# A change to a kernel

A Trainium2 kernel in raw Bass. Each change is traced through the code before it is run; then its result is given, and at the end why.

## The inputs

From the reference program:

~~~python
D_MODEL = 1024
BATCH = 1
SEQ = 512
DEPTH = 2
GRID_W = 64
CTX_LEN = 256
N_HEADS_TOTAL = 16
HEAD_DIM = D_MODEL // N_HEADS_TOTAL
N_HEADS_A = 4
N_KV_A = 2
N_HEADS_B = 4
DIFF_DIM = HEAD_DIM // 2
N_HEADS_C = 4
N_KV_C = 2
N_HEADS_D = 4
MIX_WIDTH = (N_HEADS_A + N_HEADS_B + N_HEADS_C + N_HEADS_D) * HEAD_DIM
Q_BLOCK = 128
WINDOW = 128
NA_ROWS = 8
NA_COLS = 16
ROPE_BASE = 10000.0
N_EXPERTS = 16
D_EXPERT = 1024
CAPACITY_FACTOR = 2
EPS = 1e-6
NEG_INF = -1e30
PROJ_WIDTHS = (
    N_HEADS_A * HEAD_DIM, N_KV_A * HEAD_DIM, N_KV_A * HEAD_DIM,
    N_HEADS_B * HEAD_DIM, N_HEADS_B * HEAD_DIM, N_HEADS_B * HEAD_DIM,
    N_HEADS_C * HEAD_DIM, N_KV_C * HEAD_DIM, N_KV_C * HEAD_DIM,
    N_HEADS_D * HEAD_DIM, N_HEADS_D * HEAD_DIM, N_HEADS_D * HEAD_DIM,
)
PROJ_DIM = sum(PROJ_WIDTHS)
SPLIT_POINTS = tuple(int(s) for s in np.cumsum(PROJ_WIDTHS)[:-1])
kernel_name = 'hybrid_dit_parallel_heads_ec_moe'
_drawn_inputs = setup_inputs
def setup_inputs(seed: int = 0) -> dict:
    key = jax.random.key(seed)
    ks = jax.random.split(key, 26)
    f32 = jnp.float32
    nrm = lambda k, shape, s: jax.random.normal(k, shape, f32) * s
    return {
        'x': nrm(ks[0], (BATCH, SEQ, D_MODEL), 1.0),
        'c': nrm(ks[1], (BATCH, D_MODEL), 1.0),
        'ctx': nrm(ks[2], (BATCH, CTX_LEN, D_MODEL), 1.0),
        'c_ctx': nrm(ks[3], (D_MODEL,), 1.0),
        'w_ada': nrm(ks[4], (DEPTH, D_MODEL, 6 * D_MODEL), 0.5 * D_MODEL ** -0.5),
        'b_ada': nrm(ks[5], (DEPTH, 6 * D_MODEL), 0.02),
        'g_pre_mix': 1.0 + nrm(ks[6], (DEPTH, D_MODEL), 0.05),
        'g_post_mix': 1.0 + nrm(ks[7], (DEPTH, D_MODEL), 0.05),
        'g_pre_ffn': 1.0 + nrm(ks[8], (DEPTH, D_MODEL), 0.05),
        'g_post_ffn': 1.0 + nrm(ks[9], (DEPTH, D_MODEL), 0.05),
        'w_in': nrm(ks[10], (DEPTH, D_MODEL, PROJ_DIM), D_MODEL ** -0.5),
        'w_out': nrm(ks[11], (DEPTH, MIX_WIDTH, D_MODEL), MIX_WIDTH ** -0.5),
        'q_gain_a': 1.0 + nrm(ks[12], (DEPTH, HEAD_DIM), 0.05),
        'k_gain_a': 1.0 + nrm(ks[13], (DEPTH, HEAD_DIM), 0.05),
        'lam_q1': nrm(ks[14], (DEPTH, DIFF_DIM), 0.1),
        'lam_k1': nrm(ks[15], (DEPTH, DIFF_DIM), 0.1),
        'lam_q2': nrm(ks[16], (DEPTH, DIFF_DIM), 0.1),
        'lam_k2': nrm(ks[17], (DEPTH, DIFF_DIM), 0.1),
        'subln_gain_b': 1.0 + nrm(ks[18], (DEPTH, HEAD_DIM), 0.05),
        'sink_c': nrm(ks[19], (DEPTH, N_HEADS_C), 0.5),
        'rpb_d': nrm(ks[20], (DEPTH, N_HEADS_D, 2 * NA_ROWS - 1, 2 * NA_COLS - 1), 0.5),
        'w_router': nrm(ks[21], (DEPTH, D_MODEL, N_EXPERTS), D_MODEL ** -0.5),
        'w_gate': nrm(ks[22], (DEPTH, N_EXPERTS, D_MODEL, D_EXPERT), D_MODEL ** -0.5),
        'w_up': nrm(ks[23], (DEPTH, N_EXPERTS, D_MODEL, D_EXPERT), D_MODEL ** -0.5),
        'w_down': nrm(ks[24], (DEPTH, N_EXPERTS, D_EXPERT, D_MODEL), D_EXPERT ** -0.5),
    }
def setup_inputs(seed=0):
    import zlib
    import numpy as np
    out = dict(_drawn_inputs(seed))
    spreads = {}
    factors = {'q_gain_a': 4.196, 'k_gain_a': 5.514, 'sink_c': 8.0}
    for name, (base, spread) in spreads.items():
        noise = np.random.default_rng([zlib.crc32(name.encode()), seed]).standard_normal(out[name].shape)
        drawn = base * np.exp(spread * noise) if base else spread * noise
        out[name] = jnp.asarray(drawn.astype(out[name].dtype))
    for name, factor in factors.items():
        out[name] = (out[name] * factor).astype(out[name].dtype)
    return out
~~~

## The kernel

This version passes the check below. Parts that the changes do not touch are left out, as marked.

~~~python
from contextlib import ExitStack
import math
import numpy as np
import concourse.bass as bass
from concourse import mybir
F32 = mybir.dt.float32
F32R = mybir.dt.float32r
U32 = mybir.dt.uint32
ALU = mybir.AluOpType
ACT = mybir.ActivationFunctionType
AX_X = mybir.AxisListType.X
P = 128
D = 1024
KC = D // P
SEQ, CTX = 512, 256
NT, NC = (SEQ + CTX) // P, CTX // P
DEPTH = 2
HD = 64
GRID_W = 64
PROJ = 2560
NE = 16
CAP_X, CAP_C = 2 * SEQ // NE, 2 * CTX // NE
EPS = 1e-6
NEG = -1e30
SCALE = HD ** -0.5
SCALE_B = (HD // 2) ** -0.5
INV_SCALE = 1.0 / SCALE
KiB = 256
GROUPS = [
    [("qa", 0, 256, 0), ("ka", 256, 128, 0), ("v", 384, 128, 0)],
    [("qb", 0, 256, 256), ("kb", 256, 256, 128)],
    [("v", 0, 256, 128), ("qc", 256, 256, 512)],
    [("kc", 0, 128, 384), ("v", 128, 128, 384), ("qd", 256, 256, 768)],
    [("kd", 0, 256, 512), ("v", 256, 256, 512)],
]
KV_SPAN = [(256, 512), (256, 512), (0, 256), (0, 256), (0, 512)]
def lam_init(l):
    return 0.8 - 0.6 * math.exp(-0.3 * l)
def rope_table():
    t = np.arange(SEQ)
    parts = []
    for dim in (HD, HD // 2):
        n = dim // 4
        inv = (np.float32(10000.0) ** (-np.arange(n, dtype=np.float32) / np.float32(n))).astype(np.float32)
        rows = (t // GRID_W).astype(np.float32)
        cols = (t % GRID_W).astype(np.float32)
        ang = np.concatenate([rows[:, None] * inv, cols[:, None] * inv], axis=-1).astype(np.float32)
        cos, sin = np.cos(ang), np.sin(ang)
        parts += [np.repeat(cos, 2, axis=1), np.stack([-sin, sin], axis=-1).reshape(SEQ, dim)]
    return np.concatenate(parts, axis=1).astype(np.float32)
def attention_plan():
    entries, scores, values, steps = [], [], [], []
    turned = 0
    def turn(l, t, x):
        nonlocal turned
        entries.append(dict(turn=True, l=l, t=t, mixer="ABCD"[x], x=x, no=turned, slot=len(entries),
                            before=len(scores)))
        turned += 1
        part.append(entries[-1])
    for l in range(DEPTH):
        part = []
        tiles = range(0 if l < DEPTH - 1 else NC, NT)
        order = [(t, x) for t in tiles for x in range(4)]
        turn(l, *order[0])
        for at, (t, x) in enumerate(order):
            i = t - NC
            mixer, no = "ABCD"[x], turned - 1
            for h in range(4):
                for c in range(2 if mixer == "B" else 1):
                    u = dict(turn=False, l=l, t=t, i=i, mixer=mixer, h=h, c=c, k=len(scores), slot=len(entries),
                             q=no)
                    if i < 0:
                        u["segs"], u["vt"] = [(0, 0, 256)], [0, 1]
                    elif mixer == "C":
                        first, n = max(i - 1, 0), 3 if 0 < i < NT - NC - 1 else 2
                        u["segs"] = [(0, 0, 256), (256, CTX + P * first, 256)]
                        if n == 3:
                            u["segs"].append((512, CTX + P * (first + 2), P))
                        u["vt"] = [0, 1] + [NC + first + j for j in range(n)]
                        u["left"] = i > 0
                        u["right"] = i < NT - NC - 1
                    else:
                        u["segs"], u["vt"] = [(0, 0, 512), (512, 512, 256)], list(range(NT))
                    u["nk"] = len(u["vt"]) * P
                    u["kv"] = (0, 2, 6, 8)[x] + (h // 2 if mixer in "AC" else h)
                    u["ocol"] = 256 * x + HD * h
                    scores.append(u)
                    entries.append(u)
                    part.append(u)
                    if mixer != "B" or c == 1:
                        u["m"] = len(values)
                        values.append(u)
                    if (h, c) == (1, 0) and at + 1 < len(order):
                        turn(l, *order[at + 1])
        steps.append(part)
    wide = diffs = 0
    for v in values:
        wide += v["nk"] > 512
        v["wide"] = wide
        diffs += v["mixer"] == "B"
        v["diffs"] = diffs
    out = []
    for l, part in enumerate(steps):
        rows = [dict(entry=u, turn=[], pv=[]) for u in part] + [dict(entry=None, turn=[], pv=[]) for _ in range(4)]
        base = part[0]["slot"]
        for v in values:
            if v["l"] == l:
                lag = 3 if v["mixer"] == "B" else 2
                rows[v["slot"] - base + lag]["turn"].append(v)
                rows[v["slot"] - base + lag + 1]["pv"].append(v)
        for no, row in enumerate(rows):
            row["no"] = no
        out.append(rows)
    return entries, scores, values, out
ENTRIES, SCORES, VALUES, STEPS = attention_plan()
TURNS = [e for e in ENTRIES if e["turn"]]
def _counts():
    raw_read, done = [], 0
    for l in range(DEPTH):
        for t in range(NT):
            for g in range(5):
                reads = not (g == 2 and l == DEPTH - 1 and t < NC)
                done += reads
                raw_read.append(done if reads else 0)
    p_last = []
    for u in SCORES:
        k = u["k"] - 4
        p_last.append(0 if k < 0 else min(v["m"] for v in VALUES if v["k"] >= k) + 1)
    sinks, done = [], 0
    for u in SCORES:
        done += u["mixer"] == "C"
        sinks.append(done)
    return raw_read, p_last, sinks
RAW_READ, P_LAST, SINKS = _counts()
ADA_ORDER = [q for i in range(8) for q in (8 + 2 * i, 9 + 2 * i, i)]
ROW_TILES = [(l, t) for l in range(DEPTH) for t in range(0 if l < DEPTH - 1 else NC, NT)]
LAYER_ROWS = [[n for n, (l, _) in enumerate(ROW_TILES) if l == k] for k in range(DEPTH)]
LAYER_SCORES = [[u["k"] for u in SCORES if u["l"] == k] for k in range(DEPTH)]
LAYER_VALUES = [[v["m"] for v in VALUES if v["l"] == k] for k in range(DEPTH)]
def hybrid_dit(nc, I, out, xn_dram, y_dram, rp_dram):
    with ExitStack() as ctx:
        def sb(name, shape, dt=F32):
            return ctx.enter_context(nc.sbuf_tensor(name, shape, dt))
        def sem(name):
            return ctx.enter_context(nc.semaphore(name))
        X = sb("X", [P, NT, D])
        ident = sb("ident", [P, P])
        ones = sb("ones", [P, P])
        bandL = sb("bandL", [P, P])
        bandR = sb("bandR", [P, P])
        colmask = sb("colmask", [P, GRID_W])
        rope = sb("rope", [P, NT - NC, 192])
        modcol = sb("modcol", [P, DEPTH, 48, 2])
        gcol = sb("gcol", [P, KC, 8])
        mscale = sb("mscale", [P, DEPTH, 2, 2, KC])
        gate = sb("gate", [P, DEPTH, 2, 2, KC])
        cT = sb("cT", [P, KC, 2])
        qkgain = sb("qkgain", [P, DEPTH, 2, HD])
        subgain = sb("subgain", [P, DEPTH, HD])
        sink8 = sb("sink8", [P, DEPTH, 4])
        nsink8 = sb("nsink8", [P, DEPTH, 4])
        lamv = sb("lamv", [P, DEPTH, 4, 32])
        lamp = sb("lamp", [P, DEPTH, 2, 32])
        lams = sb("lams", [P, DEPTH, 2])
        nlam = sb("nlam", [P, DEPTH])
        halfneg = sb("halfneg", [P, 8])
        st = sb("st", [P, 64])
        wr = sb("wr", [P, KC, NE])
        arena = sb("arena", [P, 170 * KiB])
        base = nc.lookup_mloc(arena).addr
        def at(kib, shape, parts=P, rounded=None):
            n = int(np.prod(shape))
            if rounded:
                v = nc.alloc_sbuf_tensor_at(rounded, [P, n], F32R, offset=base + int(kib * 1024))[0:parts, 0:n]
            else:
                v = arena[0:parts, int(kib * KiB):int(kib * KiB) + n]
            if len(shape) > 1:
                names = "abcd"[:len(shape)]
                v = v.rearrange(f"p ({' '.join(names)}) -> p {' '.join(names)}",
                                **{x: s for x, s in zip(names[1:], shape[1:])})
            return v
        ada_ring = [at(80 + 16 * s, [KC, 512]) for s in range(3)]
        ada_row = [at(128 + 2 * s, [512], parts=2) for s in range(4)]
        crow, crow2 = at(0, [D], parts=2), at(4, [D], parts=2)
        grow = at(8, [D], parts=8)
        win = [at(16 * g, [KC, 512]) for g in range(5)]
        Qrows = at(80, [NT, D])
        Krows = at(104, [NT, 768])
        V = at(122, [NT, 768])
        xn = at(140, [D])
        hT = [at(144 + 4 * s, [KC, P]) for s in range(2)]
        raw = [at(152 + 2 * s, [512]) for s in range(2)]
        tmp = [at(156, [384]), at(158, [256]), at(159, [256])]
        ada_piece = [at(160 + 4 * s, [4, 256]) for s in range(2)]
        ada_acc = [[at(100 + 2 * s + k, [256]) for k in range(2)] for s in range(2)]
        ada_bias = at(121, [P], parts=48)
        rpbT = at(0, [4, 14, GRID_W])
        Kst = at(14, [12, NT * P], rounded="Kst")
        Qst = [at(50 + 4 * s, [2, 4, P], rounded=f"Qst{s}") for s in range(2)]
        Qd_r = [at(58 + 4 * s, [2, 512], rounded=f"Qd{s}") for s in range(2)]
        Qd = [v.bitcast(F32) for v in Qd_r]
        Kd_r = [at(66 + 6 * s, [12, P], rounded=f"Kd{s}") for s in range(2)]
        Kd = [v.bitcast(F32) for v in Kd_r]
        wout = [at(x, [D]) for x in (104, 108, 112, 116, 66, 70, 74, 0)]
        Ost = Qrows
        Pb = [at(140 + 3 * s, [768]) for s in range(4)]
        PT = [at(152 + 3 * s, [768]) for s in range(2)]
        rp = at(169.5, [P], parts=60)
        OT = [at(140 + 4 * s, [KC, P]) for s in range(2)]
        junk = at(148, [D])
        upd = at(152, [D])
        diag = [at(152, [KC, P]), at(96, [KC, P])]
        GB = [at(160, [2, D]), at(104, [2, D])]
        RING = 6
        SLOT = (1, 2, 3, 0, 4, 5)
        unit = [at(16 * s, [4096]) for s in range(RING)]
        PIECES = 4
        w_hi, w_lo = ([at(96 + 8 * s + 4 * k, [2, 512], rounded=f"w_{'hl'[k]}{s}") for s in range(PIECES)] for k in range(2))
        xe = [at(128 + 4 * s, [D], parts=96) for s in range(2)]
        xeT = at(136, [KC, 96])
        xeT_hi, xeT_lo = ([at(139 + 6 * s + 3 * k, [KC, 96], rounded=f"xeT_{'hl'[k]}{s}") for s in range(2)] for k in range(2))
        hs = at(151, [D], parts=96)
        hsT = at(155, [KC, 96])
        sg = at(158, [2, 512], parts=96)
        ysc = [at(162 + 4 * s, [D], parts=96) for s in range(2)]
        affT = at(136, [NT * P], parts=NE)
        aff_rest = {0: at(139, [CTX], parts=NE), CTX: at(164, [SEQ], parts=NE)}
        fxn = [at(128 + 4 * s, [D]) for s in range(2)]
        fhT = [at(120 + 4 * s, [KC, P]) for s in range(2)]
        yrow = [at(128 + 4 * s, [D]) for s in range(2)]
        yupd = at(136, [D])
        zero = at(119, [512])
        vals = sb("vals", [NE, 96])
        idxu = sb("idxu", [NE, 96], U32)
        idxf = sb("idxf", [NE, 96])
        gT = sb("gT", [96, NE])
        idxT = sb("idxT", [96, NE + 1], U32)
        idc = sb("idc", [96, 4], U32)
        nmx = sb("nmx", [P, 8])
        sumx = sb("sumx", [P, 8])
        skx = sb("skx", [P, 8])
        rx = sb("rx", [P, 8])
        lg = sb("lg", [P, 2, NE])
        ps = ctx.enter_context(nc.psum_tensor("ps", [P, 8, 512], F32))
        def pb(b, n=1):
            return ps[:, b:b + n, :].rearrange("p b n -> p (b n)")
        s_in = sem("s_in")
        s_in2 = sem("s_in2")
        s_x = [sem("s_x0"), sem("s_x1")]
        s_const = sem("s_const")
        s_adaw = [sem(f"s_adaw{s}") for s in range(3)]
        s_csT = sem("s_csT")
        s_cs = sem("s_cs")
        s_adam = sem("s_adam")
        s_adab = [sem(f"s_adab{s}") for s in range(4)]
        s_adar = sem("s_adar")
        s_adat = sem("s_adat")
        s_mod = sem("s_mod")
        s_aw = [sem("s_aw0"), sem("s_aw1")]
        s_ap = sem("s_ap")
        s_ar = sem("s_ar")
        s_bl = sem("s_bl")
        s_zero = sem("s_zero")
        s_win = [sem(f"s_win{g}") for g in range(5)]
        s_ss = sem("s_ss")
        s_rs = sem("s_rs")
        s_xn = sem("s_xn")
        s_xt = sem("s_xt")
        s_ht = sem("s_ht")
        s_prj = sem("s_prj")
        s_raw = sem("s_raw")
        s_rawf = sem("s_rawf")
        s_hss = sem("s_hss")
        s_hrs = sem("s_hrs")
        s_kd = sem("s_kd")
        s_kt = sem("s_kt")
        s_kc = sem("s_kc")
        s_qh = sem("s_qh")
        s_ql = sem("s_ql")
        s_rpi = sem("s_rpi")
        s_rpz = sem("s_rpz")
        s_rpw = sem("s_rpw")
        s_rpl = sem("s_rpl")
        s_bias = sem("s_bias")
        s_wout = sem("s_wout")
        s_sc = sem("s_sc")
        s_mx = sem("s_mx")
        s_ex = sem("s_ex")
        s_sk = sem("s_sk")
        s_cb = sem("s_cb")
        s_tn = sem("s_tn")
        s_ta = sem("s_ta")
        s_tb = sem("s_tb")
        s_pv = sem("s_pv")
        s_o = sem("s_o")
        s_gd = sem("s_gd")
        s_gm = sem("s_gm")
        s_gb = sem("s_gb")
        s_bss = sem("s_bss")
        s_brs = sem("s_brs")
        s_on = sem("s_on")
        s_ot = sem("s_ot")
        s_oc = sem("s_oc")
        s_om = sem("s_om")
        s_oss = sem("s_oss")
        s_ors = sem("s_ors")
        s_xu = sem("s_xu")
        s_wr = sem("s_wr")
# ... lines 309 to 352 left out
        n_small = [0]
        def paired(q, mixer):
            d = HD // 2 if mixer == "B" else HD
            q = q.rearrange("p (h d) -> p h d", d=d)
            return (q.unsqueeze(2).broadcast_to([P, 256 // d, 2, d]),
                    lambda v: v.rearrange("p (h r d) -> p h r d", r=2, d=d))
        def kind(t):
            return 0 if t < NC else 1
        def first_tile(l):
            return 0 if l < DEPTH - 1 else NC
        N_CLEAR = sum(NT - first_tile(l) for l in range(DEPTH))
        @block.sync
        def _(sp):
            def small(dst, src):
                sp.dma_start(dst, src).then_inc(s_in, 16)
                n_small[0] += 1
# ... lines 369 to 372 left out
            def ada_load(n):
                if n >= 4:
                    sp.wait_ge(s_adat, n - 3)
                sp.dma_start(ada_row[n % 4], bass.AP(I["b_ada"].tensor, 512 * n, [[0, 2], [1, 512]])
                             ).then_inc(s_adab[n % 4], 16)
                if n >= 3:
                    sp.wait_ge(s_adam, n - 2)
                sp.dma_start(ada_ring[n % 3],
                             I["w_ada"][n // 12].rearrange("(c p) n -> p c n", p=P)[:, :, 512 * (n % 12):512 * (n % 12) + 512]
                             ).then_inc(s_adaw[n % 3], 16)
            def in2(dst, src):
                sp.dma_start(dst, src).then_inc(s_in2, 16)
# ... lines 385 to 417 left out
            for l in range(DEPTH):
# ... lines 419 to 440 left out
                def load_unit(e, part, slot):
                    if part < 4:
                        src = (wg, wu)[part % 2][e, :, :, 512 * (part // 2):512 * (part // 2) + 512]
                        dst = unit[slot].rearrange("p (c n) -> p c n", n=512)
                    else:
                        src = wd[e, :, 4 * (part - 4):4 * (part - 4) + 4, :]
                        dst = unit[slot].rearrange("p (c n) -> p c n", n=D)
                    sp.dma_start(dst, src).then_inc(s_w[slot], 16)
# ... lines 449 to 460 left out
                for e in range(NE):
                    E = NE * l + e
# ... lines 463 to 489 left out
        def _(pool):
            chain = [0]
            def link(ins):
                chain[0] += 1
                ins.then_inc(s_pch, 1)
                pool.wait_ge(s_pch, chain[0])
# ... lines 496 to 514 left out
            def inverse_root(dst, src, width, n_el, wait, done, value):
                pool.wait_ge(wait, value)
                link(pool.tensor_scalar(dst, src, 1.0 / width, EPS, ALU.mult, ALU.add))
                pool.tensor_tensor(dst, dst, halfneg[:, 0:n_el], ALU.pow).then_inc(done, 1)
            for l in range(DEPTH):
# ... lines 520 to 533 left out
                for e in TURNS:
                    if e["l"] != l:
                        continue
                    pool.wait_ge(s_qh, e["no"] + 1)
                    q, dup = paired(Qrows[:, e["t"], 256 * e["x"]:256 * e["x"] + 256], e["mixer"])
                    pool.tensor_tensor(dup(Qd_r[e["no"] % 2][:, 1]), q, dup(Qd[e["no"] % 2][:, 0]), ALU.subtract
                                       ).then_inc(s_ql, 1)
# ... lines 541 to 554 left out
                M = 96 if l < DEPTH - 1 else CAP_X
# ... lines 556 to 558 left out
                def gather(e):
                    E = NE * l + e
                    pool.tensor_copy(idc[0:M, e % 4:e % 4 + 1], idxT[0:M, e:e + 1]).then_inc(s_idc, 1)
                    pool.wait_ge(s_idc, E + 1)
                    if e >= 2:
                        pool.wait_ge(s_et, 2 * (E - 1))
                    pool.indirect_dma_start(out=xe[e % 2][0:M], out_offset=None, in_=xn_dram[l],
                                            in_offset=bass.IndirectOffsetOnAxis(idc[0:M, e % 4:e % 4 + 1], 0)
                                            ).then_inc(s_g[e % 2], 16)
                def split_xe(e):
                    E = NE * l + e
                    pool.wait_ge(s_ec, 2 * E + 2)
                    if e >= 2:
                        pool.wait_ge(s_pr, 16 * (E - 1))
                    full, hi, lo = xeT[:, :, 0:M], xeT_hi[e % 2][:, :, 0:M], xeT_lo[e % 2][:, :, 0:M]
                    link(pool.tensor_copy(hi, full))
                    pool.tensor_tensor(lo, full, hi.bitcast(F32), ALU.subtract).then_inc(s_xs, 1)
# ... lines 576 to 578 left out
                for e in range(NE):
                    E = NE * l + e
# ... lines 581 to 597 left out
        def _(pe):
# ... lines 599 to 607 left out
            def turn_piece(n):
                l, q = n // 12, n % 12
                pe.wait_ge(s_adar, n + 1)
                for j in range(4):
                    mm = pe.transpose(pb(4 + l)[:, 2 * (4 * q + j):2 * (4 * q + j) + 2],
                                      ada_row[n % 4][:, P * j:P * j + P], ident[0:2, 0:2])
                mm.then_inc(s_adat, 1)
            def turn_rows(n):
                pe.wait_ge(s_xn, n + 1)
                if n:
                    pe.wait_ge(s_ht, n)
                for c in range(KC):
                    mm = pe.transpose(pb(c // 4)[:, P * (c % 4):P * (c % 4) + P], xn[:, P * c:P * c + P], ident[:])
                mm.then_inc(s_xt, 1)
# ... lines 622 to 653 left out
            def gate_rows(s, banks):
                q = gate_no[0]
                pe.wait_ge(s_gd, q + 1)
                if q:
                    pe.wait_ge(s_gb, q)
                for h in range(2):
                    mm = pe.matmul(pb(banks[h]), ones[:], diag[s][:, 4 * h:4 * h + 4, :].rearrange("p c n -> p (c n)"),
                                   start=True, stop=True)
                mm.then_inc(s_gm, 1)
                gate_no[0] += 1
            for l in range(DEPTH):
                def only_kv(t):
                    return l == DEPTH - 1 and t < NC
                if l:
                    turn_rows(NT * l)
                for t in range(NT):
                    n = NT * l + t
                    pe.wait_ge(s_ht, n + 1)
                    for g in range(5):
                        G = 5 * n + g
# ... lines 674 to 697 left out
                for step in STEPS[l]:
                    u = step["entry"]
                    if u:
                        S = pb(2 * (u["slot"] % 2), 2)
# ... lines 702 to 709 left out
                    elif u:
                        r0, r1 = (HD * u["c"], HD * u["c"] + HD) if u["mixer"] == "B" else (0, P)
                        pe.wait_ge(s_ex, TURNS[u["q"]]["slot"] + 1)
                        for col, src, width in u["segs"]:
# ... lines 714 to 717 left out
                    for v in step["turn"]:
                        m, k = v["m"], v["k"]
                        if v["mixer"] == "B":
                            pe.wait_ge(s_cb, v["diffs"])
                        else:
                            pe.wait_ge(s_ex, v["slot"] + 1)
                        if m:
                            pe.wait_ge(s_ta, m)
                            pe.wait_ge(s_tb, v["wide"] - (v["nk"] > 512))
                        src = Pb[(k - 1) % 4] if v["mixer"] == "B" else Pb[k % 4]
                        for j in range(v["nk"] // P):
                            mm = pe.transpose(pb(4 + j // 4)[:, P * (j % 4):P * (j % 4) + P], src[:, P * j:P * j + P], ident[:])
# ... lines 730 to 742 left out
                def turn_out(n):
                    t = ROW_TILES[n][1]
                    pe.wait_ge(s_on, n + 1)
                    if n:
                        pe.wait_ge(s_oc, n)
                    for c in range(KC):
                        mm = pe.transpose(pb(c // 4)[:, P * (c % 4):P * (c % 4) + P], Ost[:, t, P * c:P * c + P], ident[:])
                    mm.then_inc(s_ot, 1)
                def turn_f(n):
                    pe.wait_ge(s_fxn, n + 1)
                    if n:
                        pe.wait_ge(s_lc, n)
                    for c in range(KC):
                        mm = pe.transpose(pb(6 + c // 4)[:, P * (c % 4):P * (c % 4) + P],
                                          fxn[n % 2][:, P * c:P * c + P], ident[:])
                    mm.then_inc(s_ft, 1)
                def logits(n):
                    pe.wait_ge(s_fh, n + 1)
                    pe.wait_ge(s_fv, n + 1)
                    for c in range(KC):
                        mm = pe.matmul(pb(6)[:, 0:NE], fhT[n % 2][:, c, :], wr[:, c, :],
                                       start=(c == 0), stop=(c == KC - 1))
                    mm.then_inc(s_lg, 1)
                def turn_aff(n):
                    pe.wait_ge(s_lp, n + 1)
                    pe.transpose(pb(7)[0:NE, 0:P], lg[:, n % 2, :], ident[:]).then_inc(s_lt, 1)
                def project(n, h):
                    if n >= 2:
                        pe.wait_ge(s_xu, n - 1)
                    pe.wait_ge(s_oc, n + 1)
                    for c in range(KC):
                        mm = pe.matmul(pb(2 + 2 * (n % 2) + h), OT[n % 2][:, c, :], wout[c][:, 512 * h:512 * h + 512],
                                       start=(c == 0), stop=(c == KC - 1))
                    if h == 1:
                        mm.then_inc(s_om, 1)
# ... lines 778 to 794 left out
                M = 96 if l < DEPTH - 1 else CAP_X
# ... lines 796 to 799 left out
                def turn_xe(e):
                    E = NE * l + e
                    pe.wait_ge(s_g[e % 2], 16 * (E // 2 + 1))
                    for half in range(2):
                        free = 2 * E if e == 0 else 2 * E - 3 + half
                        if free > 0:
                            pe.wait_ge(s_hsc, free)
                        for c in range(4 * half, 4 * half + 4):
                            mm = pe.transpose(pb(6 + half)[:, P * (c % 4):P * (c % 4) + M], xe[e % 2][0:M, P * c:P * c + P],
                                              ident[0:M, 0:M])
                        mm.then_inc(s_et, 1)
                def gate_up(e, half, part):
                    E = NE * l + e
# ... lines 813 to 826 left out
                def turn_hs(e, half):
                    E = NE * l + e
                    pe.wait_ge(s_hs, 2 * E + half + 1)
                    if e + 1 < NE:
                        pe.wait_ge(s_ec, 2 * (E + 1) + half + 1)
                    for c in range(4 * half, 4 * half + 4):
                        mm = pe.transpose(pb(6 + half)[:, P * (c % 4):P * (c % 4) + M], hs[0:M, P * c:P * c + P],
                                          ident[0:M, 0:M])
                    mm.then_inc(s_hst, 1)
                def down(e, half):
                    E = NE * l + e
                    pe.wait_ge(s_w[SLOT[4 + half]], 16 * (E + 1))
                    w = unit[SLOT[4 + half]].rearrange("p (c n) -> p c n", n=D)
                    pe.wait_ge(s_hsc, 2 * E + half + 1)
                    if half == 0 and E:
                        pe.wait_ge(s_yc, E)
                    for c in range(4):
                        for h in range(2):
                            mm = pe.matmul(pb(4 + h)[0:M, :], hsT[:, 4 * half + c, 0:M], w[:, c, 512 * h:512 * h + 512],
                                           start=(half == 0 and c == 0), stop=(half == 1 and c == 3))
                    mm.then_inc(s_wf, 1)
# ... lines 848 to 869 left out
        def _(act):
# ... lines 871 to 873 left out
            def gate_rows(s, banks):
                q = gate_no[0]
                act.wait_ge(s_gm, q + 1)
                for h in range(2):
                    ins = act.activation(GB[s][:, q % 2, 512 * h:512 * h + 512], pb(banks[h]), ACT.Copy)
                ins.then_inc(s_gb, 1)
                gate_no[0] += 1
            for l in range(DEPTH):
                rows = LAYER_ROWS[l]
                def square_rows(n):
                    t = n - NT * l
                    if n == NC:
                        act.wait_ge(s_x[1], 16)
                    if n:
                        act.wait_ge(s_rs, n)
                        act.wait_ge(s_xt, n)
                    act.activation(xn, X[:, t, :], ACT.Square, accum_out=st[:, 0:1]).then_inc(s_ss, 1)
                def modulate(n):
                    t = n - NT * l
                    act.wait_ge(s_xt, n + 1)
                    for c in range(KC):
                        ins = act.activation(hT[n % 2][:, c, :], pb(c // 4)[:, P * (c % 4):P * (c % 4) + P], ACT.Identity,
                                             scale=mscale[:, l, 0, kind(t), c:c + 1], bias=modcol[:, l, c, kind(t):kind(t) + 1])
                    ins.then_inc(s_ht, 1)
# ... lines 898 to 904 left out
                for t in range(NT):
                    n = NT * l + t
                    only_kv = l == DEPTH - 1 and t < NC
                    for g in range(5):
                        G = 5 * n + g
# ... lines 910 to 928 left out
                def high_parts(no):
                    e = TURNS[no]
                    q, dup = paired(Qrows[:, e["t"], 256 * e["x"]:256 * e["x"] + 256], e["mixer"])
                    if no >= 2:
                        act.wait_ge(s_sc, TURNS[no - 2]["slot"] + 1)
                    act.activation(dup(Qd_r[no % 2][:, 0]), q, ACT.Copy).then_inc(s_qh, 1)
# ... lines 935 to 945 left out
                for step in STEPS[l]:
# ... lines 947 to 953 left out
                    elif u:
# ... lines 955 to 959 left out
                        act.activation(Pb[k % 4][:, 0:u["nk"]], pb(2 * (u["slot"] % 2), 2)[:, 0:u["nk"]], ACT.Exp,
                                       bias=nmx[:, k % 8:k % 8 + 1], scale=SCALE_B if u["mixer"] == "B" else SCALE,
                                       accum_out=sumx[:, k % 8:k % 8 + 1]).then_inc(s_ex, 1)
                        if u["mixer"] == "C":
                            act.activation(skx[:, k % 8:k % 8 + 1], sink8[:, l, u["h"]:u["h"] + 1], ACT.Exp,
                                           bias=nmx[:, k % 8:k % 8 + 1], scale=SCALE).then_inc(s_sk, 1)
# ... lines 966 to 972 left out
                def store_out(n):
                    act.wait_ge(s_ot, n + 1)
                    if n >= 2:
                        act.wait_ge(s_om, n - 1)
                    act.activation(OT[n % 2].rearrange("p c n -> p (c n)"), pb(0, 2), ACT.Copy).then_inc(s_oc, 1)
                def square_out(n):
                    act.wait_ge(s_om, n + 1)
                    if n:
                        act.wait_ge(s_ors, n)
                        act.wait_ge(s_fss, n)
                    act.activation(junk, pb(2 + 2 * (n % 2), 2), ACT.Square, accum_out=st[:, 24:25]).then_inc(s_oss, 1)
                def store_f(n):
                    t = ROW_TILES[n][1]
                    act.wait_ge(s_ft, n + 1)
                    if n >= 2:
                        act.wait_ge(s_lg, n - 1)
                    for c in range(4):
                        ins = act.activation(fhT[n % 2][:, c, :], pb(6)[:, P * c:P * c + P], ACT.Identity,
                                             scale=mscale[:, l, 1, kind(t), c:c + 1],
                                             bias=modcol[:, l, 24 + c, kind(t):kind(t) + 1])
                    ins.then_inc(s_fh, 1)
                def square_f(n):
                    act.wait_ge(s_xu, n + 1)
                    if n:
                        act.wait_ge(s_frs, n)
                    act.activation(junk, X[:, ROW_TILES[n][1], :], ACT.Square, accum_out=st[:, 26:27]).then_inc(s_fss, 1)
                def exp_logits(n):
                    act.wait_ge(s_lm, n + 1)
                    if n >= 2:
                        act.wait_ge(s_lt, n - 1)
                    act.activation(lg[:, n % 2, :], pb(6)[:, 0:NE], ACT.Exp, bias=st[:, 32 + n % 2:33 + n % 2],
                                   accum_out=st[:, 34 + n % 2:35 + n % 2]).then_inc(s_le, 1)
# ... lines 1005 to 1017 left out
                M = 96 if l < DEPTH - 1 else CAP_X
                def modulate_xe(e):
                    E = NE * l + e
# ... lines 1021 to 1032 left out
                def exp_gate(e, half):
                    E = NE * l + e
                    act.wait_ge(s_pr, 16 * E + 8 * half + 8)
                    if E:
                        act.wait_ge(s_hs, 2 * (E - 1) + half + 1)
                    act.activation(sg[0:M, half, :], pb(2 * half)[0:M, :], ACT.Exp, scale=-1.0).then_inc(s_eg, 1)
                def high_pieces(e, first, last):
                    if e == NE:
                        return
                    for q in range(first, last):
                        part, piece = q // 4, 16 * (NE * l + e) + q
                        if q % 4 == 0:
                            act.wait_ge(s_w[SLOT[part]], 16 * (NE * l + e + 1))
                        if piece >= PIECES:
                            act.wait_ge(s_pr, piece - PIECES + 1)
                        act.activation(w_hi[piece % PIECES].rearrange("p c n -> p (c n)"),
                                       unit[SLOT[part]][:, D * (q % 4):D * (q % 4) + D], ACT.Copy).then_inc(s_hi, 1)
# ... lines 1050 to 1052 left out
                def store_y(e):
                    E = NE * l + e
                    act.wait_ge(s_wf, 2 * E + 2)
                    if e >= 2:
                        act.wait_ge(s_sct, 16 * (E - 1))
                    for h in range(2):
                        ins = act.activation(ysc[e % 2][0:M, 512 * h:512 * h + 512], pb(4 + h)[0:M, :], ACT.Copy,
                                             scale=gT[0:M, e:e + 1])
                    ins.then_inc(s_yc, 1)
# ... lines 1062 to 1082 left out
        def _(dve):
            chain = [0]
            def link(ins):
                chain[0] += 1
                ins.then_inc(s_vch, 1)
                dve.wait_ge(s_vch, chain[0])
# ... lines 1089 to 1096 left out
            def normalise(n):
                dve.wait_ge(s_rs, n + 1)
                if n:
                    dve.wait_ge(s_xt, n)
                dve.tensor_scalar(xn, X[:, n % NT, :], st[:, 1:2], None, ALU.mult).then_inc(s_xn, 1)
            def modulation(l):
                for s in range(2):
                    for k in range(2):
                        dve.scalar_tensor_tensor(mscale[:, l, s, k, :], modcol[:, l, 24 * s + 8:24 * s + 16, k], 1.0,
                                                 gcol[:, :, 4 * s + l], ALU.add, ALU.mult)
                        ins = dve.tensor_tensor(gate[:, l, s, k, :], modcol[:, l, 24 * s + 16:24 * s + 24, k],
                                                gcol[:, :, 4 * s + 2 + l], ALU.mult)
                ins.then_inc(s_mod, 1)
# ... lines 1110 to 1149 left out
            def gate_rows(l, s, k):
                q = gate_no[0]
                if q:
                    dve.wait_ge(s_gm, q)
                for c in range(KC):
                    ins = dve.tensor_scalar(diag[s][:, c, :], ident[:], gate[:, l, s, k, c:c + 1], None, ALU.mult)
                ins.then_inc(s_gd, 1)
                gate_no[0] += 1
            for l in range(DEPTH):
# ... lines 1159 to 1173 left out
                def place(what, width, dst, t, src):
                    dim = HD // 2 if what[1] == "b" else HD
                    out = (Qrows if what[0] == "q" else Krows)[:, t, dst:dst + width]
                    if what[1] == "d" or t < NC:
                        return dve.tensor_copy(out, src)
                    rotate(src, t, width // dim, dim)
                    return dve.tensor_tensor(out, tmp[1][:, 0:width], tmp[2][:, 0:width], ALU.add)
                if l:
                    normalise(NT * l)
                for t in range(NT):
                    n = NT * l + t
                    only_kv = l == DEPTH - 1 and t < NC
                    for g in range(5):
                        G = 5 * n + g
# ... lines 1188 to 1255 left out
                for step in STEPS[l]:
                    u = step["entry"]
                    if u and not u["turn"]:
                        k, S = u["k"], pb(2 * (u["slot"] % 2), 2)
                        dve.wait_ge(s_sc, u["slot"] + 1)
                        if u["mixer"] == "C" and u["i"] >= 0:
                            if u["left"]:
                                link(dve.tensor_tensor(S[:, 256:384], S[:, 256:384], bandL[:], ALU.add))
                            if u["right"]:
                                e = u["nk"]
                                link(dve.tensor_tensor(S[:, e - P:e], S[:, e - P:e], bandR[:], ALU.add))
                        if u["mixer"] == "D" and u["i"] >= 0:
                            s0 = 6 - 2 * u["i"]
                            link(dve.tensor_tensor(S[:, 256:768], S[:, 256:768],
                                                   rpbT[:, u["h"], s0:s0 + 8, :].rearrange("p s c -> p (s c)"), ALU.add))
                        nm = nmx[:, k % 8:k % 8 + 1]
                        link(dve.tensor_reduce(nm, S[:, 0:u["nk"]], AX_X, ALU.max, negate=True))
                        if u["mixer"] == "C":
                            dve.tensor_scalar(nm, nm, nsink8[:, l, u["h"]:u["h"] + 1], SCALE, ALU.min, ALU.mult).then_inc(s_mx, 1)
                        else:
                            dve.tensor_scalar(nm, nm, SCALE_B if u["mixer"] == "B" else SCALE, None, ALU.mult).then_inc(s_mx, 1)
                    j = step["no"]
                    prev = STEPS[l][j - 1]["entry"] if j else None
                    if prev and not prev["turn"] and prev["mixer"] == "B" and prev["c"] == 1:
                        k = prev["k"]
                        dve.wait_ge(s_ex, prev["slot"] + 1)
# ... lines 1282 to 1295 left out
                    for v in step["pv"]:
                        m, k = v["m"], v["k"]
                        dst = Ost[:, v["t"], v["ocol"]:v["ocol"] + HD]
                        if v["mixer"] == "B":
                            dve.wait_ge(s_pv, m + 1)
                            dve.tensor_copy(dst, pb(6 + m % 2)[:, 0:HD]).then_inc(s_o, 1)
                        else:
                            r = rx[:, k % 8:k % 8 + 1]
                            if v["mixer"] == "C":
                                dve.wait_ge(s_sk, SINKS[k])
                                link(dve.tensor_tensor(sumx[:, k % 8:k % 8 + 1], sumx[:, k % 8:k % 8 + 1],
# ... lines 1307 to 1325 left out
                def update(n):
                    t = ROW_TILES[n][1]
                    dve.wait_ge(s_ors, n + 1)
                    link(dve.scalar_tensor_tensor(upd, pb(2 + 2 * (n % 2), 2), st[:, 25:26], GB[0][:, kind(t), :],
                                                  ALU.mult, ALU.mult))
                    dve.tensor_tensor(X[:, t, :], X[:, t, :], upd, ALU.add).then_inc(s_xu, 1)
                def normalise_f(n):
                    dve.wait_ge(s_frs, n + 1)
                    if n >= 2:
                        dve.wait_ge(s_ft, n - 1)
                        dve.wait_ge(s_fst[n % 2], 16 * (n // 2))
                    dve.tensor_scalar(fxn[n % 2], X[:, ROW_TILES[n][1], :], st[:, 27:28], None, ALU.mult).then_inc(s_fxn, 1)
                def store_f(n):
                    t = ROW_TILES[n][1]
                    dve.wait_ge(s_ft, n + 1)
                    if n >= 2:
                        dve.wait_ge(s_lg, n - 1)
                    for c in range(4, 8):
                        ins = dve.tensor_scalar(fhT[n % 2][:, c, :], pb(7)[:, P * (c - 4):P * (c - 4) + P],
                                                mscale[:, l, 1, kind(t), c:c + 1], modcol[:, l, 24 + c, kind(t):kind(t) + 1],
                                                ALU.mult, ALU.add)
                    ins.then_inc(s_fv, 1)
                def affinities(n):
                    dve.wait_ge(s_lg, n + 1)
                    dve.tensor_reduce(st[:, 32 + n % 2:33 + n % 2], pb(6)[:, 0:NE], AX_X, ALU.max, negate=True
                                      ).then_inc(s_lm, 1)
                    dve.wait_ge(s_le, n + 1)
                    link(dve.reciprocal(st[:, 36 + n % 2:37 + n % 2], st[:, 34 + n % 2:35 + n % 2]))
                    dve.tensor_scalar(lg[:, n % 2, :], lg[:, n % 2, :], st[:, 36 + n % 2:37 + n % 2], None, ALU.mult
                                      ).then_inc(s_lp, 1)
                def store_aff(n):
                    t = ROW_TILES[n][1]
                    dve.wait_ge(s_lt, n + 1)
                    dve.tensor_copy(affT[:, P * t:P * t + P], pb(7)[0:NE, 0:P]).then_inc(s_lc, 1)
                def top(lo, hi, cap, col):
                    src = affT[:, lo:hi]
                    for r in range(col, col + cap, 8):
                        link(dve.max(vals[:, r:r + 8], src))
                        ins = dve.max_index(idxu[:, r:r + 8], vals[:, r:r + 8], src)
                        if r + 8 < col + cap:
                            rest = aff_rest[lo]
                            ins = dve.match_replace(rest, vals[:, r:r + 8], src, -1.0)
                            src = rest
                        link(ins)
                    return dve.tensor_scalar(idxf[:, col:col + cap], idxu[:, col:col + cap],
                                             float(lo - P * first_tile(l)), None, ALU.add)
# ... lines 1372 to 1392 left out
                M = 96 if l < DEPTH - 1 else CAP_X
# ... lines 1394 to 1396 left out
                def low_pieces(e, first, last):
                    if e == NE:
                        return
                    for q in range(first, last):
                        part, piece = q // 4, 16 * (NE * l + e) + q
                        dve.wait_ge(s_hi, piece + 1)
                        hi, lo = (v[piece % PIECES].rearrange("p c n -> p (c n)") for v in (w_hi, w_lo))
                        dve.tensor_tensor(lo, unit[SLOT[part]][:, D * (q % 4):D * (q % 4) + D], hi.bitcast(F32),
                                          ALU.subtract).then_inc(s_lo, 1)
                def hidden(e, half):
                    E = NE * l + e
                    dve.wait_ge(s_eg, 2 * E + half + 1)
                    g = sg[0:M, half, :]
                    link(dve.tensor_scalar(g, g, 1.0, None, ALU.add))
                    link(dve.reciprocal(g, g))
                    link(dve.tensor_tensor(g, g, pb(2 * half)[0:M, :], ALU.mult))
                    if E:
                        dve.wait_ge(s_hst, 2 * (E - 1) + half + 1)
                    dve.tensor_tensor(hs[0:M, 512 * half:512 * half + 512], g, pb(2 * half + 1)[0:M, :], ALU.mult
                                      ).then_inc(s_hs, 1)
                def store_hidden(e, half):
                    E = NE * l + e
                    dve.wait_ge(s_hst, 2 * E + half + 1)
                    if E:
                        dve.wait_ge(s_wf, 2 * E)
                    dve.tensor_copy(hsT[:, 4 * half:4 * half + 4, 0:M],
                                    pb(6 + half).rearrange("p (c n) -> p c n", n=P)[:, :, 0:M]).then_inc(s_hsc, 1)
# ... lines 1424 to 1447 left out
_INS = ["x", "c", "ctx", "c_ctx", "w_ada", "b_ada", "g_pre_mix", "g_post_mix", "g_pre_ffn", "g_post_ffn", "w_in", "w_out",
        "q_gain_a", "k_gain_a", "lam_q1", "lam_k1", "lam_q2", "lam_k2", "subln_gain_b", "sink_c", "rpb_d", "w_router",
        "w_gate", "w_up", "w_down"]
def kernel(**inputs):
# ... lines 1452 to 1456 left out
    aps = {n[3:]: nc.dram_tensor(n, a.shape, F32, kind="ExternalInput").ap() for n, a in arrays.items()}
    out = nc.dram_tensor("out_0", (1, SEQ, D), F32, kind="ExternalOutput").ap()
    def scratch(name, shape):
        return nc.dram_tensor(name, shape, F32, kind="Internal").ap()
# ... lines 1461 to 1467 left out
~~~

## The check

Each version is built for the chip and then run in the instruction-level simulator with its race detector on. The run must end, and the outputs must be finite and agree with the reference within bounds. A version can fail by a data race, a semaphore race, a deadlock, NaN or inf, wrong values, a read of memory that it has not written, or a refusal by the build. The simulator fills memory that was never written with NaN and refuses most reads of bytes that still belong to an earlier tile. The race detector takes semaphore waits and drains, with what follows from them, as order. Queue order serves between TensorE's matmuls and transposes, except in the row-tile case below; on another engine it does not order a compute instruction's write after an earlier compute instruction's read, whatever the distance. It also counts as data races, when nothing orders them, two engines on one PSUM bank and 32-partition quadrant, reads included; two matmuls from different row tiles of one tiling mode into one bank and quadrant; and two Pool instructions in which different Q7 cores both read or both write the same 16 partitions, the cores being counted from each operand's start partition. A wait on an engine's compute instruction covers its earlier compute instructions. Most reads of SBUF or PSUM bytes last written under another tensor's name are refused, padding included.

## Change 1, to the kernel above

~~~diff
--- before.py
+++ after.py
@@ -105,7 +105,7 @@
         base = part[0]["slot"]
         for v in values:
             if v["l"] == l:
-                lag = 3 if v["mixer"] == "B" else 2
+                lag = 3 if v["mixer"] == "B" else 3
                 rows[v["slot"] - base + lag]["turn"].append(v)
                 rows[v["slot"] - base + lag + 1]["pv"].append(v)
         for no, row in enumerate(rows):
~~~

### Trace

1. The diff has one hunk. In `attention_plan`, `lag` for mixers A, C and D goes from 2 to 3; B keeps 3. `lag` picks only the `rows` index that receives `v` in "turn" and, one later, in "pv". Affected are the transposes of `Pb` into banks 4 and 5, the copies into `PT`, the products in `pb(6 + m % 2)`, and the DVE writes of `Ost`. `k`, `m`, `slot`, `wide`, `diffs`, `P_LAST` and `SINKS` do not depend on `lag`.

2. Index range: a part of L entries gets L + 4 rows, 0 to L + 3. The last entry of a layer is D's h = 3, at row L - 1. Its turn is now at L + 2 and its pv at L + 3. L + 3 is the final row, so no index error arises.

3. Do turns stay in `m` order, as `pe.wait_ge(s_ta, m)` and the `wide` counter demand? In layer 0 the first slots are: turn 0, A h0 1, A h1 2, turn 3, A h2 4, A h3 5. Turns fall at rows 4, 5, 7, 8. B's first pair has slots 6 and 7, so its turn is at row 10. With one lag for all, rows rise strictly with `slot`, hence with `m`. At B to C, the last B at slot s turns at s + 3 and the first C (slot s + 1) at s + 4. Under lag 2 those two shared row s + 3. Each row now holds at most one turn.

4. Is `Pb`, a ring of four, long enough for a turn one row later? The exp of score k writes `Pb[k % 4]`. `P_LAST[k]` counts through the first value with k' >= k - 4. For a non-B value of score k - 4, the turn is at its slot + 3, and score k sits at slot + 4 or later. The exp that must wait therefore belongs to a later row than the turn. For k = 4, the value of k = 0 (slot 1) turns at row 4, while score 4 is at slot 6. The wait behind `P_LAST` is in the omitted ACT lines; its count is unaltered by the diff.

5. Could that wait close a cycle? The tight case is B: score k - 4 is c = 0, its value has score k - 3, and that turn is in row slot(k - 3) + 3, possibly the row of score k itself. PE issues the score first and the turn after it, so ACT's exp can wait for the turn. The turn needs `s_cb`, which DVE produces from the row after the value's slot, and `s_ta` for earlier values. An A value before the first B value (slots 5 and 7) turns at row 8 against 10, so ACT has made that copy before reaching the waiting exp. No cycle appears.

6. PE turn waits: `pe.wait_ge(s_ex, v["slot"] + 1)` now sits a row later, asking for the same count. Could a score have relied on the earlier wait to free its S bank? A score of slot s + 2 reuses the bank of slot s, and PE issues it ahead of row s + 2's turns. Even at lag 2 the turn's wait came after that score, so it could not have guarded it. The guard itself is in the omitted lines.

7. The eight-column rings: `nmx`, `sumx`, `skx` and `rx` are indexed by k % 8. A non-B pv now happens at slot + 4, where for C DVE adds `skx` into `sumx` after `s_sk`. Score k + 8 is at slot + 8 or more. ACT's exp for it follows that score's `s_mx`, a DVE increment issued after the pv work, and a wait on an engine's compute instruction covers its earlier compute instructions. DVE's rewriting of `nmx` at k + 8 likewise follows its wait for value m's `s_pv` or `s_sk`. Four rows remain.

8. `PT` and banks 6 and 7: turn to pv distance is still one row, and consecutive values keep their parity. PE's row still has turn m before pv m - 1. pv m - 2 is in an earlier row than turn m, so the reuse of `PT[m % 2]` keeps its order. DVE's pv row can only be later than the row of its copy.

9. `Ost` is `Qrows`: a later write to `Ost[:, t, 256x..]` cannot precede the Q read for (t, x). Stage ends: `OT`, `junk` and `upd` overlay `Pb` and `PT`, but their work follows the step loops on each engine, and DVE's last pv waits for `s_pv`. The omitted `sub_norm` belongs to B, whose lag is unchanged.

10. Weighing: no count changes, ordering becomes more regular, and the schedule gains one row of latency. The riskiest access is the read of `Pb[k % 4]` at slot + 3 against the exp of k + 4 at slot + 4 or beyond, closed by `P_LAST`, which counts values rather than rows. The forecast is a pass.

Verdict before the run: it passes the check (chance of passing: 94 in 100).

### Result

The version passed the check.

## Why change 1 passed

A near version deadlocked:

~~~text
DeadlockException: Deadlock detected!
simulate(): machine quiescent with 22 timeline(s) still parked — deadlock:
  core 0 I-12935: parked on SemWait { wait: SyncWait { sync_type: semaphore, id: 155, ant_name: Some("s_tn"), wait_mode: sem_ge_imm, wait_value: Some(9), wait_reg: None }, receive_overhead_ns: 4 }
  core 0 I-17542: parked on SemWait { wait: SyncWait { sync_type: semaphore, id: 158, ant_name: Some("s_pv"), wait_mode: sem_ge_imm, wait_value: Some(7), wait_reg: None }, receive_overhead_ns: 7 }
[cut]
~~~

From that version to this one:

~~~diff
--- before.py
+++ after.py
@@ -106,5 +106,5 @@
         for v in values:
             if v["l"] == l:
-                lag = 4 if v["mixer"] == "B" else 2
+                lag = 3 if v["mixer"] == "B" else 3
                 rows[v["slot"] - base + lag]["turn"].append(v)
                 rows[v["slot"] - base + lag + 1]["pv"].append(v)
~~~

The change could most easily break the order of `turn` work. PE waits `pe.wait_ge(s_ta, m)` before value m's transposes, so rows must hold values in rising m. With `lag = 3 if v["mixer"] == "B" else 3`, a value's row is its slot plus 3. Slots rise with m, so rows do too.

The near version used 4 for B and 2 otherwise. In layer 0's first tile, B's last value, m = 7, sits at slot 14 and C's first, m = 8, at slot 15. Their turns fell in rows 18 and 17. In row 17 PE would wait for `s_ta` 8, which needs the copy of m = 7, whose transposes PE issues only in row 18: a wait on its own later work.

The message fits. `s_tn` >= 9 is likely the copy waiting for m = 8's transposes. `s_pv` >= 7 matches `dve.wait_ge(s_pv, m + 1)` for m = 6 (slot 12, pv in row 17), which PE issues after that row's blocked turn.

The earlier passing kernel had 3 and 2: both values met in row 17, appended in m order. The deciding rule comes from the code.

On a chip. No chip run of this version is shown, and a pass in the simulator leaves that open.

The trace in hindsight. Step 3 decided it: it named the `m` order and the B to C boundary that the near version breaks. Steps 2, 4 and 5 recount correctly.

Step 8 is false in "PE's row still has turn m before pv m - 1": that holds only for adjacent slots. Value 1 (slot 2) has its pv in row 6, while value 2 (slot 4) turns in row 7. Its conclusion for m - 2 stands, since pv m - 2 is at slot + 4 and turn m at least at slot + 5.

Steps 4, 6, 8 and 9 rested partly on left-out lines: the wait using `P_LAST`, the S bank guard, the `PT` copies and `sub_norm`. The passing run settles those doubts for the check only.

To carry over. When a change shifts per-kind lags in a static schedule whose waits count values, check at each boundary between kinds that the shifted rows still keep the counted order, including the order within one row.
